# A change to a kernel

A Trainium2 kernel in raw Bass. Each change is traced through the code before it is run; then its result is given, and at the end why.

## The inputs

From the reference program:

~~~python
D_MODEL = 1024
BATCH = 1
SEQ = 2048
DEPTH = 1
DEC_BATCH = 8
DEC_SEQ = 8
PAST_LEN = 8192
PAGE_SIZE = 128
N_HEADS_A = 4
DK = 64
DV = 2 * DK
ROT = DK // 4
ROPE_THETA = 500000.0
A_WIDTH = N_HEADS_A * DV
QK_WIDTH = N_HEADS_A * 2 * DK
B_WIDTH = D_MODEL - A_WIDTH
N_GROUPS_B = 4
C_B = B_WIDTH // N_GROUPS_B
CHUNK = 128
IN_WIDTH = 2 * QK_WIDTH + A_WIDTH + 2 * B_WIDTH
N_EXPERT_GROUPS = 4
EXPERTS_PER_GROUP = 8
N_EXPERTS = N_EXPERT_GROUPS * EXPERTS_PER_GROUP
TOP_K = 2
D_EXPERT = 512
EXPERT_BLOCK = 128
Q_BLOCK = 128
EPS = 1e-6
NEG = -1e30
kernel_name = "hymba_diffattn_chunkgmlp_hmoe_step"
_drawn_inputs = setup_inputs
def setup_inputs(seed: int = 0) -> dict:
    key = jax.random.key(seed)
    ks = jax.random.split(key, 32)
    n_pages = PAST_LEN // PAGE_SIZE
    n_used = DEC_BATCH * n_pages
    n_pool = n_used + n_used // 4
    f32 = jnp.float32
    def nrm(k, shape, s):
        return jax.random.normal(k, shape, f32) * s
    def gain(k, shape):
        return 1.0 + 0.1 * jax.random.normal(k, shape, f32)
    page_table = jax.random.permutation(ks[4], n_pool)[:n_used].reshape(DEC_BATCH, n_pages).astype(jnp.int32)
    return {
        "x_prompt": nrm(ks[0], (BATCH, SEQ, D_MODEL), 1.0),
        "x_sample": nrm(ks[1], (DEC_BATCH, DEC_SEQ, D_MODEL), 1.0),
        "cache_k": nrm(ks[2], (DEPTH, n_pool, PAGE_SIZE, N_HEADS_A, 2, DK), 1.0),
        "cache_v": nrm(ks[3], (DEPTH, n_pool, PAGE_SIZE, N_HEADS_A, DV), 1.0),
        "page_table": page_table,
        "c_prompt": nrm(ks[5], (BATCH, D_MODEL), 1.0),
        "c_sample": nrm(ks[6], (DEC_BATCH, D_MODEL), 1.0),
        "w_ada": nrm(ks[7], (DEPTH, D_MODEL, 6 * D_MODEL), D_MODEL ** -0.5),
        "b_ada": nrm(ks[8], (DEPTH, 6 * D_MODEL), 0.02),
        "g_norm1": gain(ks[9], (DEPTH, D_MODEL)),
        "w_in": nrm(ks[10], (DEPTH, D_MODEL, IN_WIDTH), D_MODEL ** -0.5),
        "lam_p": nrm(ks[11], (DEPTH, 4, DK), 0.1),
        "g_attn": gain(ks[12], (DEPTH, N_HEADS_A, DV)),
        "g_v": gain(ks[13], (DEPTH, B_WIDTH)),
        "w_s": nrm(ks[14], (DEPTH, N_GROUPS_B, CHUNK, CHUNK), CHUNK ** -0.5),
        "b_s": gain(ks[15], (DEPTH, N_GROUPS_B, CHUNK)),
        "g_mlp": gain(ks[16], (DEPTH, B_WIDTH)),
        "w_out": nrm(ks[17], (DEPTH, D_MODEL, D_MODEL), D_MODEL ** -0.5),
        "g_norm2": gain(ks[18], (DEPTH, D_MODEL)),
        "w_router_g": nrm(ks[19], (DEPTH, D_MODEL, N_EXPERT_GROUPS), D_MODEL ** -0.5),
        "b_router_g": nrm(ks[20], (DEPTH, N_EXPERT_GROUPS), 0.01),
        "w_router_e": nrm(ks[21], (DEPTH, D_MODEL, N_EXPERTS), D_MODEL ** -0.5),
        "b_router_e": nrm(ks[22], (DEPTH, N_EXPERTS), 0.01),
        "w_exp_gate": nrm(ks[23], (DEPTH, N_EXPERTS, D_MODEL, D_EXPERT), D_MODEL ** -0.5),
        "w_exp_up": nrm(ks[24], (DEPTH, N_EXPERTS, D_MODEL, D_EXPERT), D_MODEL ** -0.5),
        "w_exp_down": nrm(ks[25], (DEPTH, N_EXPERTS, D_EXPERT, D_MODEL), D_EXPERT ** -0.5),
        "g_final": gain(ks[26], (D_MODEL,)),
    }
def setup_inputs(seed=0):
    import zlib
    import numpy as np
    out = dict(_drawn_inputs(seed))
    spreads = {}
    factors = {'b_router_g': 3.659, 'b_router_e': 4.988}
    for name, (base, spread) in spreads.items():
        noise = np.random.default_rng([zlib.crc32(name.encode()), seed]).standard_normal(out[name].shape)
        drawn = base * np.exp(spread * noise) if base else spread * noise
        out[name] = __import__('jax').numpy.asarray(drawn.astype(out[name].dtype))
    for name, factor in factors.items():
        out[name] = (out[name] * factor).astype(out[name].dtype)
    return out
~~~

## The kernel

This version passes the check below. Parts that the changes do not touch are left out, as marked.

~~~python
import math
from contextlib import ExitStack
import numpy as np
import concourse.bass as bass
from concourse import mybir
F32 = mybir.dt.float32
I32 = mybir.dt.int32
ALU = mybir.AluOpType
ACT = mybir.ActivationFunctionType
AX = mybir.AxisListType
ds = bass.ds
P = 128
D = 1024
# ... lines 14 to 27 left out
NEG_G, EPG = 4, 8
NE = NEG_G * EPG
# ... lines 30 to 34 left out
NTOK = SEQ + ST
NB = (2 * NTOK + NE * (P - 1)) // P
MOD_SHIFT1, MOD_GAIN1, MOD_GATE1, MOD_SHIFT2, MOD_GAIN2, MOD_GATE2 = range(6)
def waited(eng, sem, value):
    if not isinstance(value, int) or value > 0:
        eng.wait_ge(sem, value)
# ... lines 41 to 43 left out
class Chain:
    def __init__(self, eng, sem, base=0):
        self.eng, self.sem, self.base, self.n = eng, sem, base, 0
    def step(self, ins):
        ins.then_inc(self.sem, 1)
        self.n += 1
    def wait(self):
        self.eng.wait_ge(self.sem, self.base + self.n)
    def link(self, ins):
        self.step(ins)
        self.wait()
def modulation(nc, io, mod_dram, ident, sel, room, used):
    with ExitStack() as ctx:
        def sb(name, shape, dt=F32):
            return ctx.enter_context(nc.sbuf_tensor(name, shape, dt))
        def sem(name):
            return stage_semaphore(nc, used, name)
# ... lines 61 to 163 left out
def front(nc, io, out, dram, mem):
    with ExitStack() as ctx:
        def sb(name, shape, dt=F32):
            return ctx.enter_context(nc.sbuf_tensor(name, shape, dt))
        def sem(name):
            return stage_semaphore(nc, used, name)
# ... lines 170 to 200 left out
        held_sp = sem("front_held_sp")
# ... lines 202 to 240 left out
        with nc.Block() as block:
            @block.sync
            def _(sp):
                sp.dma_start(gain[:], dram["mod"][1, MOD_GAIN1]).then_inc(par_in, 16)
                sp.dma_start(shift[:], dram["mod"][1, MOD_SHIFT1]).then_inc(par_in, 16)
# ... lines 246 to 248 left out
                def step(n, p, R, last):
                    if not last:
                        sp.wait_ge(h_ready, n + 1)
                        nxt = 0 if p is None else p + 1
                        if p is None:
                            sp.dma_start(gain[:], dram["mod"][0, MOD_GAIN1]).then_inc(par_p_in, 16)
                            sp.dma_start(shift[:], dram["mod"][0, MOD_SHIFT1]).then_inc(par_p_in, 16)
                        sp.sem_inc(held_sp, 1)
                        sp.dma_start(x[:], io["x_prompt"][0, ds(nxt * P, P), :]).then_inc(x_in, 16)
                each_tile(sp, step)
            @block.gpsimd
            def _(pool):
                def step(n, p, R, last):
                    if p is not None:
                        pool.wait_ge(qk_ready, n + 1)
                        pool.sem_inc(held_pool, 1)
                        pool.dma_start(out["k_prompt"][ds(p * P, P), :], qk[:, QKW:2 * QKW]).then_inc(k_out, 16)
                        pool.wait_ge(v_ready, n + 1)
                        pool.sem_inc(held_pool, 1)
                        pool.dma_start(out["v_prompt"][ds(p * P, P), :], V[:, ds(p, 1), :]).then_inc(v_out, 16)
                        pool.wait_ge(qT_ready, n + 1)
                        pool.sem_inc(held_pool, 1)
                        pool.dma_start(dram["qT"][ds(p, 1)], qT[:]).then_inc(q_out, 16)
                        pool.wait_ge(obT_ready, n + 1)
                        pool.sem_inc(held_pool, 1)
                        pool.dma_start(dram["obT"][ds(p, 1)], obT[:]).then_inc(ob_out, 16)
                        pool.wait_ge(k_out, (n + 1) * 16)
                        pool.wait_ge(v_out, (n + 1) * 16)
                        pool.wait_ge(q_out, n * 16)
                        pool.wait_ge(ob_out, n * 16)
                    else:
                        pool.wait_ge(vn_ready, 1)
                        pool.dma_start(out["cv_sample"], vn[0:ST, :]).then_inc(cv_out, 16)
                        pool.wait_ge(qk_ready, 1)
                        pool.dma_start(out["k_sample"], qk[0:ST, QKW:2 * QKW]).then_inc(k_out, 16)
                        pool.wait_ge(v_ready, 1)
                        pool.dma_start(out["v_sample"], V_new[:]).then_inc(v_out, 16)
                        pool.wait_ge(cv_out, 16)
                        pool.wait_ge(k_out, 16)
                        pool.wait_ge(v_out, 16)
# ... lines 289 to 380 left out
            def _(dve):
# ... lines 382 to 393 left out
                def group_norm(src, dst, gains, R, s, ss, std, done, n, chain):
                    g3 = "p (g c) -> p g c"
                    chain.link(v.tensor_tensor(sq[0:R, :], src[0:R, :], src[0:R, :], ALU.mult))
                    v.tensor_reduce(st[0:R, s:s + GB], sq[0:R, :].rearrange(g3, g=GB), AX.X, ALU.add).then_inc(ss, 1)
# ... lines 398 to 402 left out
                def step(n, p, R, last):
                    who = int(p is not None)
                    chain = Chain(dve, own, n * LINKS + 2)
                    waited(dve, cv_out, 16 if not isinstance(n, int) or n else 0)
                    dve.wait_ge(gv_ready, n + 1)
                    group_norm(gv, vn, g_v, R, 0, gv_ss, gv_std, vn_ready, n, chain)
                    dve.wait_ge(qk_copied, n + 1)
                    zz = qk[0:R, :].rearrange("p (m d) -> p m d", d=DK)
                    hr = ROT // 2
                    tab = rope_at(n, R)
                    chain.step(v.tensor_tensor(r1[0:R], zz[:, :, 0:hr].unsqueeze(2).to_broadcast([R, 16, 2, hr]),
                                               tab(0), ALU.mult))
                    chain.link(v.tensor_tensor(r2[0:R], zz[:, :, hr:ROT].unsqueeze(2).to_broadcast([R, 16, 2, hr]),
                                               tab(1), ALU.mult))
                    v.tensor_tensor(qk[0:R, :].rearrange("p (m d) -> p m d", d=DK)[:, :, 0:ROT],
                                    r1[0:R].rearrange("p m t j -> p m (t j)"), r2[0:R].rearrange("p m t j -> p m (t j)"),
                                    ALU.add).then_inc(qk_ready, 1)
                    if not last:
                        dve.wait_ge(hT_done, n + 1)
                        norm_x(n + 1, P, chain)
                    dve.wait_ge(mix_done, n + 1)
                    dve.wait_ge(u_ready, n + 1)
                    waited(dve, obT_done, n)
                    for g in range(GB):
                        chain.step(v.scalar_tensor_tensor(out=u[0:R, g * P:(g + 1) * P], in0=mix[0:R, g, :],
                                                          scalar=bs[who][0:R, g:g + 1], in1=u[0:R, g * P:(g + 1) * P],
                                                          op0=ALU.add, op1=ALU.mult))
                    chain.wait()
                    group_norm(u, ob, g_mlp, R, 16, ob_ss, ob_std, ob_ready, n, chain)
                    assert chain.n == (LINKS if not last else LINKS - 2), chain.n
# ... lines 433 to 482 left out
def decode(nc, io, dram, mem):
    with ExitStack() as ctx:
        def sb(name, shape, dt=F32):
            return ctx.enter_context(nc.sbuf_tensor(name, shape, dt))
        def sem(name):
            return ctx.enter_context(nc.semaphore(name))
# ... lines 489 to 535 left out
        held_sp, held_act, held_dve, held_pool = (sem(f"dec_held_{e}") for e in ("sp", "act", "dve", "pool"))
# ... lines 537 to 560 left out
        def every_step(eng, start, step, finish, drain):
# ... lines 562 to 588 left out
        def pages(eng, cache, layout, ring, n, u, arrived):
            for j in range(PS):
                page = eng.value_load(table[0:1, ds(n * PS + j, 1)], min_val=0, max_val=cache.shape[1] - 1)
                eng.dma_start(ring[:, u, j, :], cache[0, ds(page, 1)].rearrange(layout)).then_inc(arrived[u], 16)
# ... lines 593 to 598 left out
        with nc.Block() as block:
            @block.sync
            def _(sp):
# ... lines 602 to 605 left out
                def load_k(n, u):
                    waited(sp, kT_done[H - 1], n - RING + 1)
                    sp.sem_inc(held_sp, 1)
# ... lines 609 to 672 left out
                def step(n, u, round_):
                    before = (n - 1, (u - 1) % RING, round_ - (u == 0))
                    if not is_last(n):
                        turn_k(n + 1, (u + 1) % RING, round_ + (u == RING - 1))
                    if not is_first(n):
                        turn_p(*before[:2])
                    score(n, u)
                    if not is_first(n):
                        times_v(*before)
# ... lines 682 to 694 left out
            def _(act):
# ... lines 696 to 704 left out
                def exps(n, u):
# ... lines 706 to 708 left out
                    nc.scalar.activation(probs[:, u % 2, :], ps_s[:, u % 2, :], ACT.Exp, bias=neg_max[:, ds(n, 1)],
                                         scale=SCALE, accum_out=sums[:, ds(n, 1)]).then_inc(e_done, 1)
# ... lines 711 to 717 left out
                def step(n, u, round_):
                    if not is_last(n):
                        keep_k(n + 1, u + 1)
                    exps(n, u)
                    if not is_first(n):
                        keep_o(n - 1)
                def finish(b):
                    act.wait_ge(gap_ready, b + 1)
                    nc.scalar.activation(wt[:], gap[:], ACT.Exp).then_inc(w_ready, 1)
# ... lines 727 to 729 left out
            def _(dve):
# ... lines 731 to 755 left out
                def start(b):
                    waited(dve, s_done, b * STEPS)
                    dve.sem_inc(held_dve, 1)
                    v.tensor_copy(q_cur[:], q_all[:, ds(b, 1)].rearrange("p o h c -> p (o h) c")).then_inc(q_ready, 1)
# ... lines 760 to 768 left out
                def maximum(n, u):
                    waited(dve, bias_done, n - 1)
                    dve.wait_ge(s_done, n + 1)
                    v.tensor_reduce(mx[:, u % 2:u % 2 + 1], ps_s[:, u % 2, :], AX.X, ALU.max).then_inc(mx_done, 1)
                    dve.wait_ge(mx_done, n + 1)
                    dve.sem_inc(held_dve, 1)
                    v.tensor_scalar(neg_max[:, ds(n, 1)], mx[:, u % 2:u % 2 + 1], -SCALE, None, ALU.mult).then_inc(bias_done, 1)
                def step(n, u, round_):
                    if not is_last(n):
                        keep_k(n + 1, u + 1)
                    if not is_first(n):
                        keep_p(n - 1, u - 1)
                    maximum(n, u)
                def finish(b):
# ... lines 783 to 791 left out
                    c.step(v.tensor_tensor(gap[:, 0:STEPS], top[:, 1:2].to_broadcast([P, STEPS]), neg_max[:, mine], ALU.subtract))
                    c.wait()
                    dve.sem_inc(held_dve, 1)
                    v.tensor_tensor(gap[:, STEPS:], top[:, 1:2], neg_new[:, ds(b, 1)], ALU.subtract).then_inc(gap_ready, 1)
# ... lines 796 to 799 left out
                    c.link(v.tensor_tensor(lw[:, STEPS:], wt[:, STEPS:], sums_new[:, ds(b, 1)], ALU.mult))
                    c.link(v.tensor_reduce(top[:, 2:3], lw[:], AX.X, ALU.add))
# ... lines 802 to 805 left out
                    c.link(v.tensor_tensor(weighted[:], o_steps[:, ds(b % 2, 1)].rearrange("p o g e -> p (o g) e"),
                                           lw[:, 0:STEPS].unsqueeze(2).to_broadcast([P, STEPS, DV]), ALU.mult))
                    c.link(v.tensor_reduce(o_sum[:], weighted[:].rearrange("p g e -> p e g"), AX.X, ALU.add))
                    dve.sem_inc(held_dve, 1)
                    v.scalar_tensor_tensor(out=o_all[:, ds(b, 1), :].rearrange("p o e -> p (o e)"),
                                           in0=o_new[:, ds(b, 1), :].rearrange("p o e -> p (o e)"), scalar=lw[:, STEPS:],
# ... lines 812 to 814 left out
                every_step(dve, start, step, finish, lambda: keep_p(ALL - 1, RING - 1))
                dve.wait_ge(picked, 1)
                v.tensor_copy(mem["o_new"][:], ps_s[0:ST, 0, :]).then_inc(own, 1)
def prompt(nc, io, dram, mem):
    with ExitStack() as ctx:
        def sb(name, shape, dt=F32):
            return ctx.enter_context(nc.sbuf_tensor(name, shape, dt))
        def sem(name):
            return ctx.enter_context(nc.semaphore(name))
# ... lines 824 to 826 left out
        NR = NEG_G + NE
# ... lines 828 to 872 left out
        held_sp, held_act, held_dve, held_pool = (sem(f"p_held_{e}") for e in ("sp", "act", "dve", "pool"))
# ... lines 874 to 901 left out
        zeroed = sem("qz_zeroed")
# ... lines 903 to 906 left out
        def tiles(eng, body):
            body(0, 0, (0, 1))
            for J in range(NG):
                with eng.Fori(1 if J == 0 else 0, 3) as r:
# ... lines 911 to 916 left out
        with nc.Block() as block:
            @block.sync
            def _(sp):
                n = 0
                for dst, src in ((w_out, io["w_out"][0].rearrange("(k p) n -> p k n", p=P)),
                                 (masks, io["c_mask_p"]), (coef, io["c_coef_p"]),
                                 (gate1, dram["mod"][1, MOD_GATE1]), (gain2, dram["mod"][1, MOD_GAIN2]),
                                 (shift2, dram["mod"][1, MOD_SHIFT2]), (g_attn, io["g_attn"].rearrange("o h e -> o (h e)").broadcast_to([P, AW]))):
# ... lines 925 to 927 left out
                sp.dma_start(b_r[:, NEG_G:], io["b_router_e"].broadcast_to([P, NE])).then_inc(par_in, 16)
# ... lines 929 to 932 left out
                sp.dma_start(q_in[:], dram["qT"][0]).then_inc(q_loaded, 16)
                sp.dma_start(x[0:ST, :], io["x_sample"].rearrange("b q d -> (b q) d")).then_inc(x_loaded, 16)
                def body(J, r, following):
                    i = 4 * J + r
                    if following:
                        sp.wait_ge(qz_ready, 8 * (i + 1))
                        sp.sem_inc(held_sp, 1)
                        sp.dma_start(q_in[:], dram["qT"][ds(i + 1, 1)]).then_inc(q_loaded, 16)
                    residual(i, True)
                def residual(k, more):
                    first = isinstance(k, int) and k == 0
                    if more:
                        sp.wait_ge(w_done, k + 1)
                        sp.sem_inc(held_sp, 1)
                        sp.dma_start(obT[:], dram["obT"][ds(k, 1)]).then_inc(ob_loaded, 16)
                    sp.wait_ge(x2_ready, k + 1)
                    sp.sem_inc(held_sp, 1)
                    if first:
                        sp.dma_start(dram["x2"][SEQ:NTOK, :], x2[0:ST, :]).then_inc(x2_out, 16)
                    else:
                        sp.dma_start(dram["x2"][ds((k - 1) * P, P), :], x2[:]).then_inc(x2_out, 16)
                    if more:
                        sp.dma_start(x[:], io["x_prompt"][0, ds(k * P, P), :]).then_inc(x_loaded, 16)
                    sp.wait_ge(h2_ready, k + 1)
                    sp.sem_inc(held_sp, 1)
                    if first:
                        sp.dma_start(dram["h2"][SEQ:NTOK, :], h2[0:ST, :]).then_inc(h2_out, 16)
                        for dst, part in ((gate1, MOD_GATE1), (gain2, MOD_GAIN2), (shift2, MOD_SHIFT2)):
                            sp.dma_start(dst[:], dram["mod"][0, part]).then_inc(mod_in, 16)
                    else:
                        sp.dma_start(dram["h2"][ds((k - 1) * P, P), :], h2[:]).then_inc(h2_out, 16)
# ... lines 964 to 968 left out
            def _(pool):
                nc.gpsimd.memset(qz[:], 0.0).then_inc(zeroed, 1)
                pool.wait_ge(zeroed, 1)
# ... lines 972 to 984 left out
                def chunk_before(J, r, h):
                    if isinstance(r, int) and r == 0:
                        return chunk_at(J - 1, 3, h) + J if J else 0
                    return chunk_at(J, r - 1, h + 1)
                def place_mask(J, r):
                    pool.wait_ge(qz_ready, 8 * (4 * J + r + 1))
                    if not (isinstance(r, int) and J == r == 0):
                        pool.wait_ge(bias_done, 2 * chunk_before(J, r, H - 1))
                        pool.sem_inc(held_pool, 1)
                    nc.gpsimd.tensor_copy(mask[:], masks[:, ds(r, 1), :].rearrange("p o k -> p (o k)")).then_inc(mask_ready, 1)
# ... lines 995 to 1005 left out
            def _(pe):
# ... lines 1007 to 1064 left out
                def body(J, r, following):
                    k = 4 * J + r
                    R = ST if isinstance(k, int) and k == 0 else P
# ... lines 1068 to 1095 left out
            def _(act):
# ... lines 1097 to 1134 left out
                def body(J, r, following):
                    k = 4 * J + r
                    R = ST if isinstance(k, int) and k == 0 else P
# ... lines 1138 to 1165 left out
            def _(dve):
# ... lines 1167 to 1170 left out
                def scores(J, r, h, chain):
# ... lines 1172 to 1174 left out
                    for c in range(J + 1):
                        for m in range(2):
# ... lines 1177 to 1186 left out
                            else:
                                chain.link(v.tensor_reduce(mx[:, m, c:c + 1], ps_s[:, bank, :], AX.X, ALU.max))
# ... lines 1189 to 1191 left out
                    chain.link(v.tensor_reduce(s2[:, 0:2], nm[:, par, :, ch], AX.X, ALU.min))
                    v.tensor_tensor(dd[:, :, ch], s2[:, 0:2].unsqueeze(2).to_broadcast([P, 2, J + 1]), nm[:, par, :, ch],
# ... lines 1194 to 1197 left out
                    chain.link(v.tensor_reduce(s2[:, 2:4], rr[:, :, ch], AX.X, ALU.add))
                    chain.link(v.reciprocal(s2[:, 4:6], s2[:, 2:4]))
                    chain.link(v.tensor_tensor(s2[:, 6:8], s2[:, 4:6], coef[:], ALU.mult))
                    chain.link(v.tensor_tensor(rr[:, :, ch], wt[:, :, ch], s2[:, 6:8].unsqueeze(2).to_broadcast([P, 2, J + 1]),
# ... lines 1202 to 1207 left out
                def norm_o(k, R, src, chain):
# ... lines 1209 to 1212 left out
                    v.tensor_reduce(st[0:R, 0:H], osq[0:R, :].rearrange(g3, g=H), AX.X, ALU.add).then_inc(o_ss, 1)
                    dve.wait_ge(o_std, k + 1)
                    chain.link(v.reciprocal(st[0:R, 16:16 + H], st[0:R, 4:4 + H]))
                    chain.link(v.tensor_tensor(osq[0:R, :].rearrange(g3, g=H), src[0:R, :].rearrange(g3, g=H),
                                               st[0:R, 16:16 + H].unsqueeze(2).to_broadcast([R, H, DV]), ALU.mult))
# ... lines 1218 to 1236 left out
                def logits(k, R):
                    dve.wait_ge(r_done, k + 1)
                    dve.sem_inc(held_dve, 1)
                    v.tensor_tensor(mem["lg"][0:R, ds(k, 1), :], ps_w[0:R, 0:1, 0:NR], b_r[0:R, :].unsqueeze(1), ALU.add)\
# ... lines 1241 to 1245 left out
                def body(J, r, following):
                    k = 4 * J + r
                    R = ST if isinstance(k, int) and k == 0 else P
# ... lines 1249 to 1270 left out
def routing(nc, io, mem, r):
    with ExitStack() as ctx:
        def sb(name, shape, dt=F32):
            return ctx.enter_context(nc.sbuf_tensor(name, shape, dt))
        def sem(name):
            return ctx.enter_context(nc.semaphore(name))
        T = NT + 1
# ... lines 1278 to 1280 left out
        before = sb("before", [P, P])
        ones = sb("ones", [P, P])
        iota = sb("iota", [P, P])
        first = sb("first", [P, NE, NE])
        tok = sb("tok", [P, T])
        m1 = sb("rt_m1", [P, T])
# ... lines 1287 to 1291 left out
        el = sb("rt_el", [P, T, NE])
        cand = sb("rt_cand", [P, T, NE])
        oh = [sb("rt_oh1", [P, T, NE]), sb("rt_oh2", [P, T, NE])]
        both = sb("rt_both", [P, T, NE])
        top = [sb("rt_top1", [P, T]), sb("rt_top2", [P, T])]
        de = sb("rt_de", [P, T])
        rank = sb("rt_rank", [P, T, NE])
        cnt = sb("rt_cnt", [P, T, NE])
        off = sb("rt_off", [P, T + 1, NE])
        nb = sb("rt_nb", [P, NE])
        cmp_b = sb("rt_cmp_b", [P, NE, MAXB])
        cmp_f = sb("rt_cmp_f", [P, NE, NE])
        start = sb("rt_start", [P, NE])
        end = sb("rt_end", [P, NE])
        dest = [sb("rt_dest1", [P, T]), sb("rt_dest2", [P, T])]
        blk = sb("rt_blk", [P, 2, T])
        row = sb("rt_row", [P, 2, T])
        ge = sb("rt_ge", [P, 2, T, NB])
# ... lines 1310 to 1315 stand in the diff
        params_in = sem("rt_params_in")
        own = sem("rt_dve_own")
        g_ready = sem("rt_g_ready")
        g_exp = sem("rt_g_exp")
# ... lines 1320 to 1326 left out
        with nc.Block() as block:
            @block.sync
            def _(sp):
                for dst, src in ((before, io["c_before"]), (iota, io["c_iota"]), (tok, io["c_tok"]),
                                 (first, io["c_first"].broadcast_to([P, NE * NE]).rearrange("p (a b) -> p a b", a=NE))):
# ... lines 1332 to 1339 left out
            def _(pe):
# ... lines 1341 to 1343 left out
                for n, w in enumerate((before, ones)):
                    pe.matmul(ps[:, 2 * n, 0:512], w[:], flat[:, 0:512], start=True, stop=True)
                    last = pe.matmul(ps[:, 2 * n + 1, 0:T * NE - 512], w[:], flat[:, 512:T * NE], start=True, stop=True)
                last.then_inc(counted, 1)
                for n in range(2 * T):
                    pe.wait_ge(pair_ready, n + 1)
                    pe.matmul(ps_tok[:, 0:NB], oh_row[:, n % 2, :], oh_blk[:, n % 2, :], start=(n == 0),
                              stop=(n == 2 * T - 1)).then_inc(pair_done, 1)
            @block.vector
            def _(dve):
                v = nc.vector
                c = Chain(dve, own)
                def spread(x, n):
                    return x.unsqueeze(2).to_broadcast([P, T, n])
                def first_max(x, n, best, cand, onehot):
                    c.link(v.tensor_reduce(best, x, AX.X, ALU.max))
                    c.link(v.tensor_tensor(cand, x, spread(best, n), ALU.is_lt))
                    c.link(v.tensor_scalar(cand, cand, BIG, None, ALU.mult))
                    c.link(v.tensor_tensor(cand, cand, iota[:, 0:n].unsqueeze(1).to_broadcast([P, T, n]), ALU.add))
                    c.link(v.tensor_reduce(m1[:], cand, AX.X, ALU.min))
                    c.link(v.tensor_tensor(onehot, iota[:, 0:n].unsqueeze(1).to_broadcast([P, T, n]), spread(m1[:], n),
# ... lines 1365 to 1372 left out
                for g in range(NEG_G):
                    c.step(v.tensor_tensor(el[:, :, g * EPG:(g + 1) * EPG], lge[:, :, g * EPG:(g + 1) * EPG],
                                           oh_g[:, :, g:g + 1].to_broadcast([P, T, EPG]), ALU.mult))
                c.wait()
                for g in range(NEG_G):
                    c.step(v.tensor_tensor(el[:, :, g * EPG:(g + 1) * EPG], el[:, :, g * EPG:(g + 1) * EPG],
                                           ng_g[:, :, g:g + 1].to_broadcast([P, T, EPG]), ALU.add))
                c.wait()
                first_max(el[:], NE, top[0][:], cand[:], oh[0][:])
                c.link(v.tensor_scalar(cand[:], oh[0][:], -3.0 * BIG, None, ALU.mult))
                c.link(v.tensor_tensor(el[:], el[:], cand[:], ALU.add))
                first_max(el[:], NE, top[1][:], cand[:], oh[1][:])
# ... lines 1385 to 1389 left out
                c.link(v.tensor_reduce(g_sum[:], gd[:], AX.X, ALU.add))
                dve.wait_ge(de_exp, 1)
                c.link(v.tensor_scalar(m1[:], de[:], 1.0, None, ALU.add))
                c.link(v.tensor_tensor(m1[:], m1[:], g_sum[:], ALU.mult))
                c.link(v.reciprocal(r["gate"][:, 0, :], m1[:]))
                c.link(v.tensor_tensor(r["gate"][:, 1, :], r["gate"][:, 0, :], de[:], ALU.mult))
                dve.wait_ge(counted, 1)
                c.step(v.tensor_copy(rank[:].rearrange("p t e -> p (t e)"),
                                     ps[:, 0:2, :].rearrange("p a n -> p (a n)")[:, 0:T * NE]))
                c.step(v.tensor_copy(cnt[:].rearrange("p t e -> p (t e)"),
                                     ps[:, 2:4, :].rearrange("p a n -> p (a n)")[:, 0:T * NE]))
# ... lines 1401 to 1404 left out
                c.link(v.tensor_tensor(cmp_b[:], nb[:].unsqueeze(2).to_broadcast([P, NE, MAXB]),
                                       iota[:, 0:MAXB].unsqueeze(1).to_broadcast([P, NE, MAXB]), ALU.is_gt))
                c.link(v.tensor_reduce(nb[:], cmp_b[:], AX.X, ALU.add))
                c.link(v.tensor_tensor(cmp_f[:], first[:], nb[:].unsqueeze(1).to_broadcast([P, NE, NE]), ALU.mult))
                c.link(v.tensor_reduce(start[:], cmp_f[:], AX.X, ALU.add))
# ... lines 1410 to 1418 stand in the diff
                for k in range(2):
                    c.link(v.tensor_tensor(cand[:], rank[:], oh[k][:], ALU.mult))
                    c.link(v.tensor_reduce(dest[k][:], cand[:], AX.X, ALU.add))
                    c.step(v.tensor_copy(r["dest"][:, k, :], dest[k][:]))
                    c.link(v.tensor_scalar(blk[:, k, :], dest[k][:], 1.0 / P, None, ALU.mult))
                    c.link(v.tensor_tensor(ge[:, k], blk[:, k, :].unsqueeze(2).to_broadcast([P, T, NB]),
                                           iota[:, 0:NB].unsqueeze(1).to_broadcast([P, T, NB]), ALU.is_ge))
                    c.link(v.tensor_reduce(blk[:, k, :], ge[:, k], AX.X, ALU.add))
# ... lines 1427 to 1429 left out
                for n in range(2 * T):
# ... lines 1431 to 1434 left out
                        c.link(v.memset(oh_row[:, n % 2, :], 0.0))
                        c.link(v.memset(oh_blk[:, n % 2, :], 0.0))
                    c.link(v.tensor_scalar(oh_row[0:R, n % 2, :], iota[0:R, :], row[0:R, k, t:t + 1], None, ALU.is_equal))
# ... lines 1438 to 1444 stand in the diff
            return ctx.enter_context(nc.sbuf_tensor(name, shape, dt))
        def sem(name):
            return ctx.enter_context(nc.semaphore(name))
# ... lines 1448 to 1452 left out
        idx = sb("gather_idx", [P, 2], I32)
        xg = sb("xg", [P, 2, D])
        xT = sb("xT", [P, KD, P])
        sg = sb("sg", [P, DE])
# ... lines 1457 to 1462 stand in the diff
        ps_y = ctx.enter_context(nc.psum_tensor("e_y", [P, 2, 512], F32))
        held_sp, held_pool = sem("e_held_sp"), sem("e_held_pool")
        gu_in = [sem("gu_in0"), sem("gu_in1")]
# ... lines 1466 to 1472 left out
        hh_ready = sem("hh_ready")
        hT_done = sem("ehT_done")
        hT_kept = sem("ehT_kept")
# ... lines 1476 to 1490 stand in the diff
                def expert_of(b):
                    return sp.value_load(r["block_expert"][0:1, ds(b, 1)], min_val=0, max_val=NE - 1)
                def load_gu(b, u):
                    e = expert_of(b)
                    waited(sp, gu_done, b - 1)
                    sp.sem_inc(held_sp, 1)
                    for dst, src in ((wg, io["w_exp_gate"]), (wu, io["w_exp_up"])):
                        sp.dma_start(dst[:, u], src[0, ds(e, 1)].rearrange("o (k p) n -> p (o k) n", p=P)).then_inc(gu_in[u], 16)
                def load_d(b, u):
                    e = expert_of(b)
                    waited(sp, y_done, b - 1)
                    sp.sem_inc(held_sp, 1)
                    sp.dma_start(wd[:, u], io["w_exp_down"][0, ds(e, 1)].rearrange("o (k p) n -> p (o k) n", p=P)).then_inc(wd_in[u], 16)
                def store_y(b, u):
                    sp.wait_ge(y_kept, b + 1)
                    sp.sem_inc(held_sp, 1)
                    sp.dma_start(dram["y"][ds(b * P, P), :], y[:, u, :]).then_inc(y_out[u], 16)
                def step(b, u, i):
                    load_gu(b, u)
                    if not isinstance(b, int) or b >= 1:
# ... lines 1511 to 1522 stand in the diff
                    waited(pool, xT_done, b - 1)
                    pool.sem_inc(held_pool, 1)
                    nc.gpsimd.tensor_copy(idx[:, u:u + 1], r["row_token"][:, ds(b, 1)]).then_inc(idx_ready, 1)
                    pool.wait_ge(idx_ready, b + 1)
# ... lines 1527 to 1533 stand in the diff
                    pe.wait_ge(x_in[u], 16 * (i + 1))
                    for k in range(KD):
                        last = pe.transpose(ps_x[:, k, :], xg[:, u, k * P:(k + 1) * P], ident[:])
                    last.then_inc(xT_done, 1)
# ... lines 1538 to 1549 left out
                def down(b, u, i):
                    pe.wait_ge(hT_kept, b + 1)
                    pe.wait_ge(wd_in[u], 16 * (i + 1))
                    waited(pe, y_kept, b)
                    for half in range(2):
                        for k in range(KF):
                            last = pe.matmul(ps_y[:, half, :], hT[:, k, :], wd[:, u, k, half * 512:(half + 1) * 512],
                                             start=(k == 0), stop=(k == KF - 1))
# ... lines 1558 to 1571 stand in the diff
                    act.wait_ge(xT_done, b + 1)
                    nc.scalar.activation(xT[:], ps_x[:], ACT.Copy).then_inc(xT_kept, 1)
                def silu(b):
                    act.wait_ge(gu_done, b + 1)
                    waited(act, hh_ready, b)
                    nc.scalar.activation(sg[:], ps_gu[:, 0, :], ACT.Silu).then_inc(sg_ready, 1)
                def keep_y(b, u, i):
                    waited(act, y_out[u], 16 * i)
                    act.wait_ge(y_done, b + 1)
# ... lines 1581 to 1593 stand in the diff
                    waited(dve, hT_done, b)
                    dve.wait_ge(sg_ready, b + 1)
# ... lines 1596 to 1602 stand in the diff
            return ctx.enter_context(nc.sbuf_tensor(name, shape, dt))
        def sem(name):
            return ctx.enter_context(nc.semaphore(name))
        gate2 = sb("gate2", [P, 2, D])
# ... lines 1607 to 1611 left out
        idx = sb("c_idx", [P, 4], I32)
# ... lines 1613 to 1615 left out
        held_sp, held_pool, held_act, held_dve = (sem(f"c_held_{e}") for e in ("sp", "pool", "act", "dve"))
# ... lines 1617 to 1625 left out
        LEAD = 4
        def each_tile(eng, step):
            for n in range(LEAD):
                step(n, n % 2, n // 2)
            with eng.Fori(LEAD // 2, NT // 2 - 1) as i:
# ... lines 1631 to 1634 left out
        def is_sample(n):
            return isinstance(n, int) and n == NT
        with nc.Block() as block:
            @block.sync
            def _(sp):
                sp.dma_start(gate2[:, 0, :], dram["mod"][0, MOD_GATE2]).then_inc(par_in, 16)
                sp.dma_start(gate2[:, 1, :], dram["mod"][1, MOD_GATE2]).then_inc(par_in, 16)
                sp.dma_start(g_final[:], io["g_final"].rearrange("(o d) -> o d", o=1).broadcast_to([P, D])).then_inc(par_in, 16)
                def load(n, u, i):
                    waited(sp, mixed, n - 1)
                    waited(sp, out_ready, n - 1)
                    sp.sem_inc(held_sp, 1)
                    if is_sample(n):
                        sp.dma_start(x[0:ST, u, :], dram["x2"][SEQ:NTOK, :]).then_inc(x_in[u], 16)
                    else:
                        sp.dma_start(x[:, u, :], dram["x2"][ds(n * P, P), :]).then_inc(x_in[u], 16)
                each_tile(sp, load)
            @block.gpsimd
            def _(pool):
                def gather(n, u, i):
                    waited(pool, mixed, n - 1)
                    pool.sem_inc(held_pool, 1)
                    col = 0 if is_sample(n) else n + 1
                    for k, dst in ((0, ya), (1, yb)):
                        at = idx[:, 2 * u + k:2 * u + k + 1]
                        nc.gpsimd.tensor_copy(at, r["dest"][:, k:k + 1, ds(col, 1)].rearrange("p o t -> p (o t)")).then_inc(idx_ready, 1)
                        pool.wait_ge(idx_ready, 2 * n + k + 1)
                        pool.sem_inc(held_pool, 1)
                        pool.indirect_dma_start(dst[:, u, :], None, dram["y"][:, :],
                                                bass.IndirectOffsetOnAxis(ap=at, axis=0)).then_inc(y_in[u], 16)
                each_tile(pool, gather)
            @block.scalar
            def _(act):
                def scale(n, u, i):
# ... lines 1669 to 1671 left out
                    nc.scalar.activation(ya[0:R, u, :], ya[0:R, u, :], ACT.Copy,
                                         scale=r["gate"][0:R, 0:1, ds(col, 1)].rearrange("p o t -> p (o t)")).then_inc(scaled, 1)
# ... lines 1674 to 1678 left out
                def store(n, u):
# ... lines 1680 to 1683 left out
                    else:
                        act.dma_start(out["y_prompt"][ds(n * P, P), :], yo[:, u, :]).then_inc(stored[u], 16)
                def step(n, u, i):
                    if not is_sample(n):
                        scale(n + 1, 1 - u, i + u)
                    root(n, u)
                    if not (isinstance(n, int) and n == 0):
                        store(n - 1, 1 - u)
# ... lines 1692 to 1697 left out
            def _(dve):
                v = nc.vector
                LINKS = 3
                def mix(n, u, i, c):
# ... lines 1702 to 1704 left out
                    c.link(v.scalar_tensor_tensor(out=yb[0:R, u, :], in0=yb[0:R, u, :],
                                                  scalar=r["gate"][0:R, 1:2, ds(col, 1)].rearrange("p o t -> p (o t)"),
# ... lines 1707 to 1712 left out
                def finish(n, u, i, c):
                    R = ST if is_sample(n) else P
                    dve.wait_ge(rooted, n + 1)
                    c.link(v.reciprocal(st[0:R, 4 + u:5 + u], st[0:R, 2 + u:3 + u]))
                    waited(dve, stored[u], 16 * i)
                    v.scalar_tensor_tensor(out=yo[0:R, u, :], in0=x[0:R, u, :], scalar=st[0:R, 4 + u:5 + u],
                                           in1=g_final[0:R, :], op0=ALU.mult, op1=ALU.mult).then_inc(out_ready, 1)
                def step(n, u, i):
                    c = Chain(dve, own, (LINKS + 1) * n - (0 if isinstance(n, int) and n == 0 else 1))
                    mix(n, u, i, c)
                    if not (isinstance(n, int) and n == 0):
                        finish(n - 1, 1 - u, i + u - 1, c)
                dve.wait_ge(par_in, 48)
                each_tile(dve, step)
                finish(NT, 0, NT // 2, Chain(dve, own, (LINKS + 1) * (NT + 1) - 1))
def setup(nc, io, mem, ident, sel):
    with ExitStack() as ctx:
        def sb(name, shape, dt=F32):
            return ctx.enter_context(nc.sbuf_tensor(name, shape, dt))
        def sem(name):
            return stage_semaphore(nc, mem["used_semaphores"], name)
# ... lines 1734 to 1751 left out
        with nc.Block() as block:
# ... lines 1753 to 1776 left out
            def _(dve):
                nc.vector.memset(mem["eps"][:], EPS)
                dve.wait_ge(small_in, loads[0])
                nc.vector.tensor_tensor(ws[:], ws[:], tril[:].unsqueeze(1).to_broadcast([P, GB, P]), ALU.mult)\
                    .then_inc(masked, 1)
                nc.vector.tensor_tensor(ws_s[:], ws_s[:], tril_s[:].unsqueeze(1).to_broadcast([ST, GB, ST]), ALU.mult)\
# ... lines 1783 to 1785 left out
                nc.vector.tensor_reduce(lam_sum[:], lam_prod[:], AX.X, ALU.add).then_inc(lam_sums, 1)
# ... lines 1787 to 1804 left out
def program(nc, io, out):
    def scratch(name, shape):
        return nc.dram_tensor(name, shape, F32).ap()
    dram = {
        "mod": scratch("scratch_mod", [2, 6, P, D]),
        "qT": scratch("scratch_qT", [NT, P, H, P]),
# ... lines 1811 to 1817 stand in the diff
            return ctx.enter_context(nc.sbuf_tensor(name, shape, dt))
        ident = sb("ident", [P, P])
        mem = {
# ... lines 1821 to 1823 left out
            "lg": sb("router_logits", [P, NT + 1, NEG_G + NE]),
# ... lines 1825 to 1828 left out
        with ExitStack() as attn:
# ... lines 1830 to 1836 left out
            with ExitStack() as proj:
# ... lines 1838 to 1843 left out
                with ExitStack() as first:
                    sel = sb("sel", [1 + DB, 2 * P], ctx=first)
                    setup(nc, io, mem, ident, sel)
                    modulation(nc, io, dram["mod"], ident, sel, mem["kT"][:], mem["used_semaphores"])
                front(nc, io, out, dram, mem)
            decode(nc, io, dram, mem)
            prompt(nc, io, dram, mem)
# ... lines 1851 to 1858 stand in the diff
        routing(nc, io, mem, routed)
        experts(nc, io, dram, mem, routed)
        combine(nc, io, out, dram, mem, routed)
# ... lines 1862 to 1889 left out
~~~

## The check

Each version is built for the chip and then run in the instruction-level simulator with its race detector on. The run must end, and the outputs must be finite and agree with the reference within bounds. A version can fail by a data race, a semaphore race, a deadlock, NaN or inf, wrong values, a read of memory that it has not written, or a refusal by the build. The simulator fills memory that was never written with NaN and refuses most reads of bytes that still belong to an earlier tile. The race detector takes semaphore waits and drains, with what follows from them, as order. Queue order serves between TensorE's matmuls and transposes, except in the row-tile case below; on another engine it does not order a compute instruction's write after an earlier compute instruction's read, whatever the distance. It also counts as data races, when nothing orders them, two engines on one PSUM bank and 32-partition quadrant, reads included; two matmuls from different row tiles of one tiling mode into one bank and quadrant; and two Pool instructions in which different Q7 cores both read or both write the same 16 partitions, the cores being counted from each operand's start partition. A wait on an engine's compute instruction covers its earlier compute instructions. Most reads of SBUF or PSUM bytes last written under another tensor's name are refused, padding included.

## Change 1, to the kernel above

~~~diff
--- before.py
+++ after.py
@@ -1310,6 +1310,7 @@
         oh_row = sb("rt_oh_row", [P, 2, P])
         oh_blk = sb("rt_oh_blk", [P, 2, NB])
         be = sb("rt_be", [P, NB])
+        live = sb("rt_live", [1, NB // 2])
         cmp_e = sb("rt_cmp_e", [P, NB, NE])
         ps = ctx.enter_context(nc.psum_tensor("rt_ps", [P, 4, 512], F32))
         ps_tok = ctx.enter_context(nc.psum_tensor("rt_ps_tok", [P, 512], F32))
@@ -1410,9 +1411,14 @@
                 c.link(v.tensor_tensor(end[:], start[:], nb[:], ALU.add))
                 c.link(v.tensor_tensor(cmp_e[:], iota[:, 0:NB].unsqueeze(2).to_broadcast([P, NB, NE]),
                                        end[:].unsqueeze(1).to_broadcast([P, NB, NE]), ALU.is_ge))
+                c.link(v.tensor_scalar(m1[0:1, 0:1], end[0:1, NE - 1:NE], 0.0, None, ALU.add))
+                c.link(v.tensor_tensor(live[:], iota[0:1, 0:NB:2], m1[0:1, 0:1].to_broadcast([1, NB // 2]), ALU.is_lt))
+                c.link(v.tensor_reduce(m1[0:1, 0:1], live[:], AX.X, ALU.add))
+                c.link(v.tensor_copy(r["pairs"][:], m1[0:1, 0:1]))
                 c.link(v.tensor_reduce(be[:], cmp_e[:], AX.X, ALU.add))
                 c.link(v.tensor_scalar(be[:], be[:], float(NE - 1), None, ALU.min))
-                c.link(v.tensor_copy(r["block_expert"][:], be[0:1, :]))
+                c.step(v.memset(r["block_expert"][:, NB:], 0))
+                c.link(v.tensor_copy(r["block_expert"][:, 0:NB], be[0:1, :]))
                 c.link(v.tensor_scalar(start[:], start[:], float(P), None, ALU.mult))
                 c.link(v.tensor_tensor(rank[:], rank[:], off[:, 0:T, :], ALU.add))
                 c.link(v.tensor_tensor(rank[:], rank[:], start[:].unsqueeze(1).to_broadcast([P, T, NE]), ALU.add))
@@ -1438,7 +1444,8 @@
                     v.tensor_scalar(oh_blk[0:R, n % 2, :], iota[0:R, 0:NB], blk[0:R, k, t:t + 1], tok[0:R, t:t + 1],
                                     ALU.is_equal, ALU.mult).then_inc(pair_ready, 1)
                 dve.wait_ge(pair_done, 2 * T)
-                c.link(v.tensor_copy(r["row_token"][:], ps_tok[:, 0:NB]))
+                c.step(v.memset(r["row_token"][:, NB:], 0.0))
+                c.link(v.tensor_copy(r["row_token"][:, 0:NB], ps_tok[:, 0:NB]))
 def experts(nc, io, dram, mem, r):
     with ExitStack() as ctx:
         def sb(name, shape, dt=F32):
@@ -1457,6 +1464,7 @@
         hh = sb("hh", [P, DE])
         hT = sb("ehT", [P, KF, P])
         y = sb("y", [P, 2, D])
+        zeros = sb("zero_rows", [P, 2, D])
         ps_x = ctx.enter_context(nc.psum_tensor("e_x", [P, KD, P], F32))
         ps_gu = ctx.enter_context(nc.psum_tensor("e_gu", [P, 2, 512], F32))
         ps_h = ctx.enter_context(nc.psum_tensor("e_h", [P, KF, P], F32))
@@ -1476,15 +1484,22 @@
         y_done = sem("y_done")
         y_kept = sem("y_kept")
         y_out = [sem("y_out0"), sem("y_out1")]
+        zeroed = sem("e_zeroed")
+        zeros_out = sem("zeros_out")
         LEAD = 4
-        def each_block(eng, step):
+        def each_block(eng, step, finish, unused=None):
+            pairs = eng.value_load(r["pairs"][0:1, 0:1], min_val=0, max_val=NB // 2)
             for b in range(LEAD):
                 step(b, b % 2, b // 2)
-            with eng.Fori(LEAD // 2, NB // 2 - 1) as i:
-                for u in range(2):
-                    step(2 * i + u, u, i)
-            for b in range(NB - 2, NB):
-                step(b, b % 2, b // 2)
+            with eng.Fori(LEAD // 2, NB // 2 + 1) as i:
+                with eng.If(i < pairs):
+                    for u in range(2):
+                        step(2 * i + u, u, i)
+                with eng.If(i == pairs):
+                    finish(i)
+                if unused:
+                    with eng.If(i >= pairs):
+                        unused(i)
         with nc.Block() as block:
             @block.sync
             def _(sp):
@@ -1511,12 +1526,20 @@
                         load_d(b - 1, 1 - u)
                     if not isinstance(b, int) or b >= 3:
                         store_y(b - 3, 1 - u)
-                each_block(sp, step)
-                load_d(NB - 1, (NB - 1) % 2)
-                for b in range(NB - 3, NB):
-                    store_y(b, b % 2)
-                for u in range(2):
-                    sp.wait_ge(y_out[u], 16 * (NB // 2))
+                    if not isinstance(b, int) and u == 1:
+                        sp.sem_inc(zeros_out, 16)
+                def finish(pairs):
+                    load_d(2 * pairs - 1, 1)
+                    for back in (3, 2, 1):
+                        store_y(2 * pairs - back, back % 2)
+                    for u in range(2):
+                        sp.wait_ge(y_out[u], 16 * pairs)
+                        sp.sem_inc(held_sp, 1)
+                def unused(i):
+                    sp.dma_start(dram["y"][ds(2 * P * i, 2 * P), :].rearrange("(u p) d -> p u d", u=2), zeros[:]).then_inc(zeros_out, 16)
+                sp.wait_ge(zeroed, 1)
+                each_block(sp, step, finish, unused)
+                sp.wait_ge(zeros_out, 16 * (NB // 2 + 1 - LEAD // 2))
             @block.gpsimd
             def _(pool):
                 def gather(b, u, i):
@@ -1527,7 +1550,7 @@
                     pool.sem_inc(held_pool, 1)
                     pool.indirect_dma_start(xg[:, u, :], None, dram["h2"][:, :],
                                             bass.IndirectOffsetOnAxis(ap=idx[:, u:u + 1], axis=0)).then_inc(x_in[u], 16)
-                each_block(pool, gather)
+                each_block(pool, gather, lambda pairs: gather(2 * pairs, 0, pairs))
             @block.tensor
             def _(pe):
                 def turn_x(b, u, i):
@@ -1558,14 +1581,12 @@
                     last.then_inc(y_done, 1)
                 def step(b, u, i):
                     gate_up(b, u, i)
-                    if not (isinstance(b, int) and b == NB - 1):
-                        turn_x(b + 1, 1 - u, i + u)
+                    turn_x(b + 1, 1 - u, i + u)
                     if not (isinstance(b, int) and b == 0):
                         down(b - 1, 1 - u, i + u - 1)
                     turn_h(b)
                 turn_x(0, 0, 0)
-                each_block(pe, step)
-                down(NB - 1, 1, NB // 2 - 1)
+                each_block(pe, step, lambda pairs: down(2 * pairs - 1, 1, pairs - 1))
             @block.scalar
             def _(act):
                 def keep_x(b):
@@ -1581,13 +1602,11 @@
                     nc.scalar.activation(y[:, u, :].rearrange("p (a n) -> p a n", a=2), ps_y[:], ACT.Copy).then_inc(y_kept, 1)
                 def step(b, u, i):
                     silu(b)
-                    if not (isinstance(b, int) and b == NB - 1):
-                        keep_x(b + 1)
+                    keep_x(b + 1)
                     if not (isinstance(b, int) and b == 0):
                         keep_y(b - 1, 1 - u, i + u - 1)
                 keep_x(0)
-                each_block(act, step)
-                keep_y(NB - 1, 1, NB // 2 - 1)
+                each_block(act, step, lambda pairs: keep_y(2 * pairs - 1, 1, pairs - 1))
             @block.vector
             def _(dve):
                 def step(b, u, i):
@@ -1596,7 +1615,8 @@
                     nc.vector.tensor_tensor(hh[:], ps_gu[:, 1, :], sg[:], ALU.mult).then_inc(hh_ready, 1)
                     dve.wait_ge(hT_done, b + 1)
                     nc.vector.tensor_copy(hT[:], ps_h[:]).then_inc(hT_kept, 1)
-                each_block(dve, step)
+                nc.vector.memset(zeros[:], 0.0).then_inc(zeroed, 1)
+                each_block(dve, step, lambda pairs: None)
 def combine(nc, io, out, dram, mem, r):
     with ExitStack() as ctx:
         def sb(name, shape, dt=F32):
@@ -1811,7 +1831,7 @@
         "obT": scratch("scratch_obT", [NT, P, GB, P]),
         "x2": scratch("scratch_x2", [NTOK, D]),
         "h2": scratch("scratch_h2", [NTOK, D]),
-        "y": scratch("scratch_y", [NB * P, D]),
+        "y": scratch("scratch_y", [(NB + 2) * P, D]),
     }
     with ExitStack() as ctx:
         def sb(name, shape, dt=F32, ctx=ctx):
@@ -1851,8 +1871,9 @@
         routed = {
             "gate": sb("gate_weights", [P, 2, NT + 1]),
             "dest": sb("dest_rows", [P, 2, NT + 1], I32),
-            "block_expert": sb("block_expert", [1, NB], I32),
-            "row_token": sb("row_token", [P, NB]),
+            "block_expert": sb("block_expert", [1, NB + 2], I32),
+            "row_token": sb("row_token", [P, NB + 2]),
+            "pairs": sb("pairs_in_use", [1, 1], I32),
         }
         nc.clear_and_free_semaphores(mem["used_semaphores"])
         nc.all_engine_barrier()
~~~

### Trace

1. The diff, in order.
- Routing buffers: new `live` [1, NB // 2], 128 bytes per partition.
- Routing DVE: four new links through `end`, `m1`, `live` into `r["pairs"]`. `block_expert` and `row_token` get memset tails.
- Experts: `zeros` [P, 2, D], 8 KiB per partition; semaphores `zeroed` and `zeros_out`. `each_block` gets a register bound and three `If` bodies.
- SP: `finish`, `unused`, and a `sem_inc(zeros_out, 16)` per loop trip.
- Pool: one extra gather.
- PE and ACT: the last-block guards go, and the tails move into `finish`.
- DVE: memset of `zeros`.
- Program: `y` has NB + 2 block rows; `block_expert` and `row_token` are two columns longer; new `pairs` [1, 1] I32.

2. Constants. NTOK = 2048 + 64 = 2112. NB = (4224 + 32·127) // 128 = 8288 // 128 = 64, so NB // 2 = 32. The old loop `Fori(2, 31)` followed by blocks 62 and 63 shows an exclusive end, so the new one runs i = 2..32, 31 trips.

3. How large is `pairs`? Experts have disjoint whole blocks, so the total B is at least 4224/128 = 33 and at most 64. `end[0:1, NE-1:NE]` is that total: the same `end` is compared in block units in `cmp_e`. `live` marks the even iota values 0, 2, ..., 62 below B, and their count is ceil(B/2). For B = 33: 0..32, 17. For B = 64: 32. So pairs lies in 17..32, above LEAD // 2 = 2 and inside the `value_load` bounds. The static lead blocks are always live, and `i == pairs` occurs exactly once, even at 32.

4. Are the four links ordered and legal? Each `c.link` increments `own` and waits for its own count. The copy of `end` follows the linked writer of `end`; `live`, the reduce and the cast each follow a wait. `m1` was last read by the linked reciprocal for `gate`, so overwriting it is ordered. All operands start at partition 0 in SBUF, are fp32, and are one-row. The last casts a small integer to I32. `Chain` counts `n` itself, so no constant goes stale.

5. Tails. `block_expert[:, NB:]` gets a step, and the following linked copy waits for both counts. The same holds for `row_token`. The two writes cover disjoint columns, 64..65 and 0..63. All 66 columns are therefore written before the experts read them.

6. Index range. With i = 32, `step` would name b = 65 and its `ds` extents reach column 65, while `unused` reaches row 66·128 = 8448. The enlarged buffers hold them, although `If(i < pairs)` never runs that body with i = 32. The extra gather uses column 2·pairs, at most 64. There the token is zero, and for smaller unused blocks `ps_tok` sums no matching pair and is zero too. Row 0 of `h2` exists.

7. Pool and PE at the boundary, pairs = 17. Blocks 0..33 are stepped. PE at b = 33 runs `turn_x(34, 0, 17)`, which waits `x_in[0]` at 16·18. Pool gathered even blocks 0..32, 17 increments of 16; the `finish` gather of block 34 gives the 18th. That gather waits `xT_done` at 33, which `turn_x(32)` has given, so no cycle arises. Its slot 0 last held block 32, which was transposed then. ACT `keep_x(34)` matches PE's extra transpose and waits 35. The printed counts balance; the guard lines at the head of `turn_x` and `keep_x` are left out.

8. Weights. `step` calls `load_d(b - 1)` for b = 1..33, giving blocks 0..32, and `finish` gives block 33. `wd_in[1]` then holds 17·16; PE's `down(33, 1, 16)` waits 16·17. `load_d(33)` waits `y_done` at 32, meaning downs 0..31, none of which needs block 33. `down(32)` was performed in step 33. That queue does not lock.

9. Output stores. Steps b = 3..33 store 0..30; `finish` stores 31, 32, 33 with slots 1, 0, 1 by `back % 2`. Their parities agree. Each `y_out[u]` reaches 16·17, as the two waits ask. `keep_y(33, 1, 16)` waits `y_out[1]` at 256: sixteen odd blocks, 1..31. Can the store of block 33 fill that count early? It waits `y_kept` at 34, after `keep_y(33)`, so no. With pairs = 32 the same sums give stores 61, 62, 63 and waits of 512.

10. Zero stores. SP waits `zeroed` before the loop, and the memset increments it on completion. DVE issues the memset ahead of its steps. For i = pairs..32, `unused` writes rows 256·i to 256·i + 255. The last real store ends at row 256·pairs − 1. No byte is shared, and i = 32 ends at 8448, exactly the size. Every row of `y` is written before `combine` passes `dram["y"][:, :]` to its gather.

11. Can `zeros_out` be short? For pairs = 17 trips 2..16 add 15·16 = 240 by `sem_inc`, and trips 17..32 add 16·16 = 256 by DMA. The total is 496, and the wait is 16·(33 − 2) = 496. For pairs = 32, 480 + 16 = 496. The condition `not isinstance(b, int) and u == 1` excludes lead blocks and gives one increment per trip.

12. Can different increments meet that wait? The Trainium skill's "DMA: Bandwidth & Descriptors" warns of two DMAs in flight sharing a semaphore when a middle value is awaited. Here the only wait asks for the whole sum, so no subset reaches it. The same page advises a dedicated DMA semaphore that is 0 at first DMA use, and this one stands at 240 or more from SP's own increments. That departs from the advice; yet SP issues all the plain increments earlier, nothing awaits a middle value, and the arithmetic remains exact. A builder objection is an unknown, not a printed fault.

13. Do the final waits protect reuse? The `y_out` waits in `finish` are followed by `sem_inc(held_sp, 1)`, and the final `zeros_out` wait stands last in SP's body. Thus neither `zeros` nor `y` is released with a DMA outstanding.

14. Space. Experts: `wg`, `wu`, `wd` at 32 KiB each, the printed small buffers about 26 KiB, `zeros` 8 KiB; the growth is small against that. No PSUM is added.

15. Engines reading `pairs`. All five take `value_load` from `r["pairs"]`, which DVE wrote and waited for in the routing block. ACT now needs the block boundary to order it behind that write, a boundary already needed for Pool's and SP's reads of routed data. When B is odd the last live pair includes one empty block: expert index clamped at 31, token 0, finite output that no `dest` names.

16. Forecast. No printed count is unmatched. The riskiest new access is the zero store sharing `zeros_out` with plain increments; `sp.wait_ge(zeros_out, 16 * (NB // 2 + 1 - LEAD // 2))` equals the full sum for every pairs. The remaining risk is an unseen builder rule on `If` bodies or mixed increments. A pass is expected.

Verdict before the run: it passes the check (chance of passing: 80 in 100).

### Result

The version passed the check.

## Why change 1 passed

A near version was refused by the build:

~~~text
negative_wait: it waits on a semaphore against a negative constant, or a register that may be negative, for which a chip waits for ever: leave such a wait out: ['Activation_tmp_14601', 'PE_tmp_14508', 'Pool_tmp_14189', 'SP_tmp_14047', 'SP_tmp_14061']
~~~

From that version to this one (the hunks that bear on the fault; 7 others are left out):

~~~diff
--- before.py
+++ after.py
@@ -1483,14 +1485,20 @@
         y_kept = sem("y_kept")
         y_out = [sem("y_out0"), sem("y_out1")]
+        zeroed = sem("e_zeroed")
+        zeros_out = sem("zeros_out")
         LEAD = 4
-        def each_block(eng, step, finish):
-            pairs = eng.value_load(r["pairs"][0:1, 0:1], min_val=LEAD // 2, max_val=NB // 2)
+        def each_block(eng, step, finish, unused=None):
+            pairs = eng.value_load(r["pairs"][0:1, 0:1], min_val=0, max_val=NB // 2)
             for b in range(LEAD):
                 step(b, b % 2, b // 2)
-            with eng.Fori(LEAD // 2, NB // 2) as i:
+            with eng.Fori(LEAD // 2, NB // 2 + 1) as i:
                 with eng.If(i < pairs):
                     for u in range(2):
                         step(2 * i + u, u, i)
-            finish(pairs)
+                with eng.If(i == pairs):
+                    finish(i)
+                if unused:
+                    with eng.If(i >= pairs):
+                        unused(i)
         with nc.Block() as block:
             @block.sync
~~~

The fragile place is `finish`, whose waits are computed from a register. With argument p, Pool's gather waits for `xT_done` at 2p − 1, PE's `down` for `y_kept` at 2p − 1, ACT's `keep_y` for `y_out[1]` at 16(p − 1), and SP's `load_d` for `y_done` at 2p − 2. All are negative at p = 0. `waited` drops only integer constants, never a register expression.

The near version called `finish(pairs)` after the loop, with `pairs` from `value_load(..., min_val=LEAD // 2, ...)`. The build named waits on Activation, PE, Pool and SP, likely these and one of SP's stores. It evidently did not take that `min_val` as a proof.

Here `finish(i)` stands under `with eng.If(i == pairs):` inside `Fori(LEAD // 2, NB // 2 + 1)`. Its argument is the loop variable, 2 to 32, so the least targets are 3, 3, 16 and 2. `pairs` itself is only compared, so `min_val=0` costs nothing. As pairs is 17 to 32 for this token count, exactly one trip runs `finish`.

The deciding rule, that a possibly negative register wait is refused, comes from the message. With 17 to 32 pairs the near version's waits would be positive on a chip, but that was not run.

The trace in hindsight. The forecast was right. Steps 3, 7, 8, 9 and 11 decided it: pairs in 17..32, one `finish`, and counts that balance, 496 on `zeros_out` for both 17 and 32 pairs. One remark in step 7 is false: it says that the guard lines at the head of `turn_x` and `keep_x` are left out, but by the line numbers both functions are printed whole, with only the `x_in[u]` wait and the `xT_done` wait at their heads; the counts in that step stand. The trace never asked whether a wait target could be negative, which is what the near version was refused for; step 3's bound pairs ≥ 17 shows the real values are safe but not what the builder can prove. Step 14 took the weight buffers' sizes from unprinted declarations. The pass settles for the checker the doubts of steps 12 and 16, on mixed plain and DMA increments and on the `If` bodies; it says nothing of the chip there.

To carry over. When a static tail becomes one driven by a loaded register, work out the least value of every wait target from a bound the builder accepts; here the loop variable's range served where `min_val` on the load did not.
